# A change to a kernel

A Trainium2 kernel in raw Bass. Each change is traced through the code before it is run; then its result is given, and at the end why.

## The inputs

From the reference program:

~~~python
D_MODEL = 1024
BATCH = 1
SEQ = 2048
DEPTH = 1
D_MIX = D_MODEL
HG_HEADS = 4
HG_DK = 128
HG_DV = 128
HG_WIDTH = HG_HEADS * HG_DV
HG_CHUNK = 64
AT_HEADS = 8
AT_HEAD_DIM = 64
AT_WIDTH = AT_HEADS * AT_HEAD_DIM
DILATED_PATTERNS = ((128, 1), (512, 4), (2048, 16))
ATT_BLOCK = 128
ROPE_THETA = 10000.0
NORM_EPS = 1e-6
IN_SPLITS = (HG_HEADS * HG_DK, HG_HEADS * HG_DK, HG_WIDTH, HG_WIDTH,
             AT_WIDTH, AT_WIDTH, AT_WIDTH, AT_WIDTH)
IN_COLS = sum(IN_SPLITS)
kernel_name = "hgrn2_dilated_attn_parallel_hybrid"
_drawn_inputs = setup_inputs
def setup_inputs(seed: int = 0) -> dict:
    key = jax.random.key(seed)
    ks = jax.random.split(key, 8)
    x = jax.random.normal(ks[0], (BATCH, SEQ, D_MODEL), jnp.float32)
    norm_w = 1.0 + 0.02 * jax.random.normal(ks[1], (DEPTH, D_MODEL), jnp.float32)
    w_in = jax.random.normal(ks[2], (DEPTH, D_MODEL, IN_COLS), jnp.float32) * D_MODEL ** -0.5
    hgrn_lb_logits = 0.5 * jax.random.normal(ks[3], (DEPTH + 1, HG_HEADS * HG_DK), jnp.float32)
    hg_norm_w = 1.0 + 0.02 * jax.random.normal(ks[4], (DEPTH, HG_HEADS * HG_DV), jnp.float32)
    w_out = jax.random.normal(ks[5], (DEPTH, D_MIX, D_MODEL), jnp.float32) * D_MIX ** -0.5
    final_norm_w = 1.0 + 0.02 * jax.random.normal(ks[6], (D_MODEL,), jnp.float32)
    return {"x": x, "norm_w": norm_w, "w_in": w_in, "hgrn_lb_logits": hgrn_lb_logits,
            "hg_norm_w": hg_norm_w, "w_out": w_out, "final_norm_w": final_norm_w}
def setup_inputs(seed=0):
    import zlib
    import numpy as np
    out = dict(_drawn_inputs(seed))
    spreads = {}
    factors = {'norm_w': 4.613, 'hgrn_lb_logits': 2.71, 'hg_norm_w': 7.514, 'final_norm_w': 2.738}
    for name, (base, spread) in spreads.items():
        noise = np.random.default_rng([zlib.crc32(name.encode()), seed]).standard_normal(out[name].shape)
        drawn = base * np.exp(spread * noise) if base else spread * noise
        out[name] = __import__('jax').numpy.asarray(drawn.astype(out[name].dtype))
    for name, factor in factors.items():
        out[name] = (out[name] * factor).astype(out[name].dtype)
    return out
~~~

## The kernel

This version passes the check below. Parts that the changes do not touch are left out, as marked.

~~~python
import itertools
from contextlib import ExitStack
import numpy as np
import concourse.bass as bass
from concourse import mybir
F32 = mybir.dt.float32
F32R = mybir.dt.float32r
I32 = mybir.dt.int32
ALU = mybir.AluOpType
ACT = mybir.ActivationFunctionType
P = 128
SEQ, D = 2048, 1024
KT_N = D // P
TILES = SEQ // P
HG_UNITS, AT_UNITS = 4, 4
DENSE = HG_UNITS
AT_BLOCKS = AT_UNITS * 4
AT_TILES = AT_UNITS * 16
HG_PIECES = 4 * (2 * HG_UNITS + 3)
GC = 256
PIECES = 4
X_SLOTS = 4
Q_SLOTS = 3
NEAR_SLOTS = 3
FAR_SLOTS = 6
AT_SLOTS = 3
MX_SLOTS = 4
BLOCKS = 4
BT = SEQ // BLOCKS
CH = BT // P
HD = 64
EPS = 1e-6
PARTS = 8
# ... lines 34 to 51 stand in the diff
        if n + 1 < AT_BLOCKS:
            groups += [("A", n + 1), ("B", n + 1)]
        groups.append(("Z", n))
    return [(kind, n, part) for kind, n in groups for part in range(PARTS)]
def filler_bank(kind, n):
    if n == 0 and kind != "Z":
        return 0 if kind == "A" else 7
    index = 3 * n + {"A": -1, "B": 0, "Z": 4}[kind]
# ... lines 60 to 64 left out
def far_runs(tile):
    runs, kk, many = [], 0, tile // CH % BLOCKS + 1
    while kk < many:
        run = min(many - kk, FAR_SLOTS - far_slot(tile, kk) % FAR_SLOTS)
# ... lines 69 to 72 left out
    return sum(len(far_runs(z)) for z in range(tile % 2, tile + 1, 2))
def build(nc, x, w_groups, w_units, w_out, norm_w, gate_g, lb_logits, final_w, rope, near_mask, far_mask, tri_masks, out):
    vg_dram = nc.dram_tensor("values_gates", (HG_UNITS, SEQ, GC), F32, kind="Internal").ap()
    v_dram = nc.dram_tensor("values", (2, SEQ, GC), F32, kind="Internal").ap()
    mixed_dram = nc.dram_tensor("mixed", (SEQ, D // 2), F32, kind="Internal").ap()
# ... lines 78 to 80 left out
    with ExitStack() as ctx:
# ... lines 82 to 84 left out
        def sem(name):
            return ctx.enter_context(nc.semaphore(name))
        bank = [ctx.enter_context(nc.psum_tensor(f"bank{i}", [P, 512], F32)) for i in range(8)]
        U_HI, U_LO, W_AT, STAGE, IDENT, SG, VG, ROOM_AT, NW = 0, 16384, 32768, 40960, 41984, 42112, 42368, 42880, 57040
        ROOM = NW - ROOM_AT
        u_hi = at("u_hi", U_HI, [KT_N, SEQ], F32R)
        u_lo = at("u_lo", U_LO, [KT_N, SEQ], F32R)
        w_hi = [at(f"w_hi{s}", W_AT + 4096 * s, [KT_N, GC], F32R) for s in range(2)]
        w_lo = [at(f"w_lo{s}", W_AT + 4096 * s + 2048, [KT_N, GC], F32R) for s in range(2)]
        stage = [at(f"stage{s}", STAGE + 512 * s, [2, GC]) for s in range(2)]
        ident = at("ident", IDENT, [P])
# ... lines 96 to 114 left out
        lb_all, omlb_all = r.take(HG_UNITS), r.take(HG_UNITS)
        lb, omlb = r.take(1), r.take(1)
        lb_in, lb_tmp = r.take(2, HG_UNITS), r.take(HG_UNITS)
        half_neg = r.take(16)
        g_all = r.take(HG_UNITS + 1, P)
        g_cur = r.take(P)
        qb, kb, fb, Ab, Rb, Vb = (r.take(BT) for _ in range(6))
        sgq, osq = r.take(BT), r.take(BT)
        base_k, base_q, lev8, lev16, lev32, lev64 = (r.take(BT) for _ in range(6))
        q_in = r.take(BT)
        st = r.take(CH, P)
        k_tok = r.take(CH, P)
        states = [r.take(CH, P) for _ in range(2)]
        tot = {h: r.take(BT // h) for h in (8, 16, 32, 64, 128)}
        vg_blk = [r.take(CH, GC) for _ in range(2)]
        ms_o, rs_o = r.take(CH), r.take(CH)
# ... lines 131 to 155 left out
        r1, _ = take("r1", [BT])
        t2, t2_at = take("t2", [BT])
        t3, _ = take("t3", [BT])
# ... lines 159 to 161 left out
        far_v, _ = take("far_v", [FAR_SLOTS, P])
        near_v, _ = take("near_v", [NEAR_SLOTS, P])
        p_far, _ = take("p_far", [2, BT])
        far_m, _ = take("far_m", [BT])
        gate, _ = take("gate", [BT])
# ... lines 167 to 170 left out
        w16, _ = take("w16", [2, 2, CH])
# ... lines 172 to 201 left out
        lo_done, vz_ready, sig_done = sem("lo_done"), sem("vz_ready"), sem("sig_done")
        gate_done, gated, vg_stored0 = sem("gate_done"), sem("gated"), sem("vg_stored0")
        vg_stored1, q_ready, f_ready = sem("vg_stored1"), sem("q_ready"), sem("f_ready")
        sq_done, f_read, q_read = sem("sq_done"), sem("f_read"), sem("q_read")
        fk_ready, lev_ready, lev_mm = sem("fk_ready"), sem("lev_ready"), sem("lev_mm")
        lev_read, kt_mm, kt_read = sem("lev_read"), sem("kt_mm"), sem("kt_read")
        u_mm, st_ready, o_mm = sem("u_mm"), sem("st_ready"), sem("o_mm")
        osq_done, rs_done, out_done0 = sem("osq_done"), sem("rs_done"), sem("out_done0")
# ... lines 210 to 215 stand in the diff
        z_done, roped, qk_hi = sem("z_done"), sem("roped"), sem("qk_hi")
        qk_lo, ks_landed, tab_landed = sem("qk_lo"), sem("ks_landed"), sem("tab_landed")
# ... lines 218 to 239 left out
        vg_stored = [vg_stored0, vg_stored1]
        vg_loaded = [vg_loaded0, vg_loaded1]
        out_stored = [out_stored0, out_stored1]
        fill = filler_parts()
        AHEAD = 12
# ... lines 245 to 268 left out
        def vz_bank(t, beside):
            return {"prologue": (bank[7], bank[0]), "hgrn": (bank[7], bank[4]), "dense": (bank[1], bank[2])}[beside][t % 2]
# ... lines 271 to 276 left out
        def _(sp):
            def after(semaphore, value):
                sp.wait_ge(semaphore, value)
                if not isinstance(value, int):
                    sp.sem_inc(passed_sp, 1)
            def load_piece(n, i):
                if not (isinstance(n, int) and 4 * n + i < 2):
                    after(lo_done, n * 4 + (i - 1))
                sp.dma_start(stage[i % 2][:, :, :],
                             w_groups[bass.ds(n, 1), :, 2 * i:2 * i + 2, :].rearrange("a p k c -> (a p) k c"))\
                    .then_inc(w_landed[i % 2], 16)
            def phase1_store(U, t, values=False):
                if values:
                    after(sig_done, U * 16 + (t + 1))
                    sp.dma_start(v_dram[U - HG_UNITS, t * P:(t + 1) * P, :], vg_tile[t % 2][:, :]).then_inc(vg_stored[t % 2], 16)
                    return
                after(gated, U * 16 + (t + 1))
                sp.dma_start(vg_dram[bass.ds(U, 1), t * P:(t + 1) * P, :].rearrange("a t c -> (a t) c"),
                             vg_tile[t % 2][:, :]).then_inc(vg_stored[t % 2], 16)
# ... lines 296 to 305 left out
            sp.dma_start(lb_in, lb_logits).then_inc(lb_landed, 16)
            sp.dma_start(g_all, gate_g).then_inc(g_landed, 16)
            load_x(2)
            load_piece(0, 2)
            load_x(3)
            load_piece(0, 3)
            sp.dma_start(tri, tri_masks).then_inc(tri_landed, 16)
# ... lines 313 to 357 stand in the diff
                sp.dma_start(xr[t % MX_SLOTS][:, :], x[t * P:(t + 1) * P, :]).then_inc(xr_landed[t % MX_SLOTS], 16)
            def load_attended(t):
                sp.dma_start(at_in[t % AT_SLOTS][:, :, :],
                             at_dram.rearrange("(k p) s -> p k s", k=4)[:, :, t * P:(t + 1) * P]).then_inc(at_landed[t % AT_SLOTS], 16)
            def store_output(n):
                v, b = divmod(n, BLOCKS)
                sp.dma_start(at_dram[v * P:(v + 1) * P, b * BT:(b + 1) * BT], wide[:, 0, :]).then_inc(comb_stored, 16)
# ... lines 365 to 370 left out
            def load_near(T):
                v, t = divmod(T, TILES)
                src = v_dram[v // 2, t * P:(t + 1) * P, (v % 2) * P:(v % 2 + 1) * P]
# ... lines 374 to 514 left out
            for t in range(TILES - MX_SLOTS, TILES):
                after(fin_done, t + 1)
                sp.dma_start(out[t * P:(t + 1) * P, :], hh[t % 2][:, :]).then_inc(fin_stored[t % 2], 16)
            after(fin_stored[0], TILES // 2 * 16)
# ... lines 519 to 542 stand in the diff
                pe.wait_ge(xn_done, t + 1)
                if t >= 2:
                    pe.wait_ge(un_done, t - 1)
                for k in range(KT_N):
# ... lines 547 to 550 left out
            x_transposes(1)
            for t in range(TILES):
# ... lines 553 to 617 stand in the diff
                if part == 0:
                    if kind == "A":
                        pe.wait_ge(lo_done, HG_PIECES - 4 if v == 0 else unit_pieces(v)[2])
# ... lines 621 to 635 left out
                sl = slice(b * BT, (b + 1) * BT)
# ... lines 637 to 651 left out
            def output_matmuls(t, half, k):
# ... lines 653 to 672 left out
                yield last
            out_fill = [(t, half, k) for t, half in ((0, 0), (0, 1), (1, 0)) for k in range(KT_N)]
            def between(T, first, many):
                if T <= AT_TILES - 4:
# ... lines 677 to 685 stand in the diff
                    pe.wait_ge(z_done, AT_BLOCKS - 1)
                elif t == 1:
                    pe.wait_ge(z_done, AT_BLOCKS)
                elif t < 4:
# ... lines 690 to 695 left out
            pe.wait_ge(q_read, HG_UNITS * 4 + ONE)
            pe.wait_ge(sig_done, HG_UNITS * 16 + 16)
            for kind in "AB":
# ... lines 699 to 705 stand in the diff
                v, t = divmod(T, TILES)
                own = ks[h][:, :]
                if t == 0:
                    return bass.AP(tensor=own.tensor, offset=own.offset, ap=[own.ap[0], [P, CH], [1, 32]])
# ... lines 710 to 824 left out
        def _(act):
            def split_hi(n, i, slot):
                act.wait_ge(w_landed[i % 2], n * 32 + 16 * (i // 2 + 1))
                nc.scalar.copy(w_hi[slot][:, 2 * i:2 * i + 2, :], stage[i % 2][:, :, :]).then_inc(hi_done, 1)
            def split_unit_hi(piece):
                hi, _, raw = dst_of(piece)
                act.wait_ge(w_landed[piece % 2], 16 * (piece // 2 + 1))
                nc.scalar.copy(hi, raw).then_inc(hi_done, 1)
            def phase1_tile(U, t, beside):
                vz = vz_bank(t, beside)
                act.wait_ge(vz_ready, U * 16 + (t + 1))
                if not (isinstance(U, int) and U == 0 and t < 2):
                    act.wait_ge(vg_stored[t % 2], U * 128 + 16 * (t // 2))
                if isinstance(U, int) and U >= HG_UNITS:
                    nc.scalar.copy(vg_tile[t % 2][:, :], vz[:, 0:GC]).then_inc(sig_done, 1)
# ... lines 840 to 849 stand in the diff
                    if step >= 1:
                        act.wait_ge(xsq_done, step)
                    nc.scalar.activation(xsq, xt[step % X_SLOTS], ACT.Square,
                                         accum_out=ss[:, step:step + 1]).then_inc(xsq_done, 1)
                t = step - 2
                if 0 <= t < TILES:
                    act.wait_ge(un_done, t + 1)
                    nc.scalar.copy(u_hi[:, :, t * P:(t + 1) * P], un[t % 2]).then_inc(uhi_done, 1)
                if step < 3:
                    for i in ((0,), (1, 2), (3,))[step]:
                        split_hi(0, i, 0)
                if step == 3:
                    act.wait_ge(lb_step, 2)
# ... lines 863 to 903 stand in the diff
                nc.scalar.copy(turned[0][:, 0, :], r1[:, :])
                nc.scalar.copy(turned[1][:, 0, :], t3[:, :]).then_inc(qk_hi, 1)
            act.wait_ge(vz_ready, (DENSE + 1) * 16)
# ... lines 907 to 909 left out
                phase1_tile(DENSE + 1, t, "dense")
# ... lines 911 to 1016 left out
        def _(pool):
            def split_lo(n, i, slot):
                pool.wait_ge(hi_done, n * 4 + (i + 1))
                nc.gpsimd.tensor_tensor(w_lo[slot][:, 2 * i:2 * i + 2, :], stage[i % 2][:, :, :],
                                        w_hi[slot][:, 2 * i:2 * i + 2, :].bitcast(F32), ALU.subtract)\
                    .then_inc(lo_done, 1)
            def split_unit_lo(piece):
                hi, lo, raw = dst_of(piece)
                pool.wait_ge(hi_done, piece + 1)
                nc.gpsimd.tensor_tensor(lo, raw, hi.bitcast(F32), ALU.subtract).then_inc(lo_done, 1)
            def phase1_tile(U, t, beside):
                z = vg_tile[t % 2][:, P:GC]
                if not (isinstance(U, int) and U >= HG_UNITS):
                    pool.wait_ge(sig_done, U * 16 + (t + 1))
# ... lines 1031 to 1038 stand in the diff
            nc.gpsimd.affine_select(out=ident[:, :], in_=ident[:, :], compare_op=ALU.not_equal, fill=1.0,
                                    base=0, pattern=[[-1, P]], channel_multiplier=1).then_inc(const_ready, 1)
            own = 2
            for step in range(TILES + 4):
# ... lines 1043 to 1053 left out
                if step == 3:
                    pool.wait_ge(g_landed, 16)
                    nc.gpsimd.tensor_copy(g_cur, g_all[:, 0, :]).then_inc(pool_step, 1)
                    own += 1
# ... lines 1058 to 1095 stand in the diff
                return ap.rearrange("p (m c) -> p c m", c=CH)
            def keys_first(n, pieces):
                pool.wait_ge(lo_done, pieces)
# ... lines 1099 to 1163 left out
        def _(dve):
            count = [0]
            def tick(ins):
                count[0] += 1
                ins.then_inc(dve_step, 1)
                return count[0]
            def settle(upto=None):
                dve.wait_ge(dve_step, upto or count[0])
            def restart():
                settle()
                dve.sem_clear(dve_step)
                count[0] = 0
# ... lines 1176 to 1221 left out
            dve.sem_inc(lev_read, 2)
            def halves(ap, h):
                v_ = ap.rearrange("p (n s h) -> p n s h", s=2, h=h)
                return v_[:, :, 0, :], v_[:, :, 1, :]
            def bc(t_ap, side, h):
# ... lines 1227 to 1235 stand in the diff
                    elif kind == "L":
                        dve.wait_ge(fk_ready, u * 4 + (b + 1 + ONE))
                        dve.wait_ge(q_read, u * 4 + (b + 1 + ONE))
                        dve.wait_ge(lev_mm, u * 20 + (5 * b + 1))
# ... lines 1240 to 1276 left out
                        for l, (h, lev) in enumerate(((8, lev8), (16, lev16), (32, lev32), (64, lev64))):
                            dve.wait_ge(lev_mm, u * 20 + (5 * b + l + 2))
# ... lines 1279 to 1291 stand in the diff
                            k_scaled = tick(tt(k0, k0, bc(tot[h], 1, h)))
                            settle(q_copied)
                            if h < 64:
                                q_scaled = tick(tt(q1, q1, bc(tot[h], 0, h)))
                            else:
                                dve.wait_ge(o_mm, u * 4 + (b + ONE))
# ... lines 1298 to 1302 left out
                    elif kind == "M":
# ... lines 1304 to 1306 left out
                        for l in range(LEVELS):
# ... lines 1308 to 1311 left out
                            src = bank[2 + l % 2][:, :].rearrange("p (c t) -> p c t", c=CH)
                            half = bank[2 + l % 2][:, 0:BT // 2].rearrange("p (c t) -> p c t", c=CH)
                            if l == 0:
                                last = nc.vector.copy_predicated(st, tri[:, l:l + 1, :].to_broadcast([P, CH, P]), src)
                            elif l < 3:
                                h = 4 << l
                                sel = tri[:, l:l + 1, 0:P // 2].to_broadcast([P, CH, P // 2])
                                into = st.rearrange("p c (n s h) -> p c n s h", s=2, h=h)[:, :, :, 1, :]
                                last = nc.vector.copy_predicated(into, sel.rearrange("p c (n h) -> p c n h", h=h),
# ... lines 1321 to 1327 stand in the diff
                        dve.wait_ge(u_mm, u * 4 + (b + 1 + ONE))
                        for c in range(CH):
                            if b == BLOCKS - 1 and c == CH - 1:
# ... lines 1331 to 1339 left out
                        dve.sem_inc(st_ready, 1)
                    elif kind == "Z":
                        dve.wait_ge(rs_done, u * 4 + (b + 1 + ONE))
                        for c in range(CH):
                            last = (nc.vector.scalar_tensor_tensor(
                                out=vg_blk[b % 2][:, c, P:GC], in0=bank[6][:, c * P:(c + 1) * P],
# ... lines 1346 to 1353 stand in the diff
                dve.wait_ge(a_ready, n + 1)
                dve.wait_ge(tab_landed, 16 * (n + 1))
# ... lines 1356 to 1473 left out
                    nc.vector.scalar_tensor_tensor(out=gate_of(n), in0=gate_of(n), scalar=1.0, in1=bank[filler_bank("Z", n)][:, :],
                                                   op0=ALU.add, op1=ALU.mult).then_inc(z_done, 1)
# ... lines 1476 to 1512 left out
    half = HD // 2
# ... lines 1514 to 1521 left out
    step = qi + (CH - 1) * P - np.arange(BT)[None, :]
# ... lines 1523 to 1528 left out
        later = pairs.reshape(P, P // (2 * h), 2, h)[:, :, 1, :].reshape(P, P // 2)
# ... lines 1530 to 1538 left out
    for U in range(HG_UNITS):
# ... lines 1540 to 1571 left out
~~~

## The check

Each version is built for the chip and then run in the instruction-level simulator with its race detector on. The run must end, and the outputs must be finite and agree with the reference within bounds. A version can fail by a data race, a semaphore race, a deadlock, NaN or inf, wrong values, a read of memory that it has not written, or a refusal by the build. The simulator fills memory that was never written with NaN and refuses most reads of bytes that still belong to an earlier tile. The race detector takes semaphore waits and drains, with what follows from them, as order. Queue order serves between TensorE's matmuls and transposes, except in the row-tile case below; on another engine it does not order a compute instruction's write after an earlier compute instruction's read, whatever the distance. It also counts as data races, when nothing orders them, two engines on one PSUM bank and 32-partition quadrant, reads included; two matmuls from different row tiles of one tiling mode into one bank and quadrant; and two Pool instructions in which different Q7 cores both read or both write the same 16 partitions, the cores being counted from each operand's start partition. A wait on an engine's compute instruction covers its earlier compute instructions. Most reads of SBUF or PSUM bytes last written under another tensor's name are refused, padding included.

## Change 1, to the kernel above

~~~diff
--- before.py
+++ after.py
@@ -34,18 +34,43 @@
 LEVELS = 5
 MASKED = -1e30
 ONE = 1
-HG_STEPS = ([("P", 0), ("K", 0), ("L", 0), ("P", 1)] + [("T", t) for t in range(5)]
-            + [("M", 0), ("K", 1), ("L", 1), ("P", 2), ("O", 0), ("T", 5), ("T", 6)]
-            + [("M", 1), ("Z", 0), ("K", 2), ("L", 2), ("P", 3), ("O", 1), ("T", 7), ("T", 8)]
-            + [("M", 2), ("Z", 1), ("K", 3), ("L", 3), ("T", 9), ("O", 2)] + [("T", t) for t in range(10, 15)]
-            + [("M", 3), ("Z", 2), ("T", 15), ("O", 3), ("Z", 3)])
-SPLIT_AT = {"prologue": (1, 4, 7, 10), "hgrn": (8, 10, 11, 13)}
-def tiles_before(kind, b):
-    return sum(k == "T" for k, _ in HG_STEPS[:HG_STEPS.index((kind, b))])
-def odd_before(kind, b):
-    return tiles_before(kind, b) // 2 * 2
-def blocks_before(kind, tile):
-    return sum(k == kind for k, _ in HG_STEPS[:HG_STEPS.index(("T", tile))])
+HG_BLOCKS = HG_UNITS * BLOCKS
+HG_TILES = ((3, 3, 3, 3), (4, 4, 4, 4), (4, 4, 4, 4), (2, 2, 6, 6))
+SPLIT_AT = (1, 4, 7, 10)
+def hg_steps():
+    steps = [("N", 0, 0), ("G", 0, 0), ("G", 0, 1), ("P", 0, 0)] + [("V", 0, i) for i in range(2)]
+    steps += [("G", 0, 2), ("G", 0, 3), ("K", 0, 0), ("L", 0, 0), ("P", 0, 1)]
+    steps += [("V", 0, 2), ("V", 0, 3)] + [("T", 0, t) for t in range(4)]
+    for n in range(HG_BLOCKS):
+        u, b = divmod(n, BLOCKS)
+        tile = sum(HG_TILES[u][:b]) + (4 if u == 0 else 0)
+        tiles = [("T", u, tile + i) for i in range(HG_TILES[u][b])]
+        steps.append(("M", u, b))
+        if n + 1 < HG_BLOCKS:
+            steps += [("K", *divmod(n + 1, BLOCKS)), ("L", *divmod(n + 1, BLOCKS))]
+        if b == 0 and u > 0:
+            steps += [("V", u, 2), ("V", u, 3)]
+        if n + 2 < HG_BLOCKS:
+            steps.append(("P", *divmod(n + 2, BLOCKS)))
+        else:
+            steps += tiles[:2]
+            tiles = tiles[2:]
+        if b == 1:
+            steps += [("H", u, 0), ("H", u, 1)]
+        steps.append(("O", u, b))
+        if b == 1:
+            steps += [("W", u, 0), ("W", u, 1), tiles[0], ("H", u, 2), ("W", u, 2), tiles[1], ("H", u, 3), ("W", u, 3)]
+            tiles = tiles[2:]
+        if b == BLOCKS - 1 and u + 1 < HG_UNITS:
+            steps += [("G", u + 1, 0), ("G", u + 1, 1)] + tiles + [("N", u + 1, 0)]
+            steps += [("V", u + 1, 0), ("V", u + 1, 1), ("G", u + 1, 2), ("G", u + 1, 3)]
+        else:
+            steps += tiles
+        steps.append(("Z", u, b))
+    return steps
+HG_STEPS = hg_steps()
+def steps_before(kind, step):
+    return sum(k == kind for k, _, _ in HG_STEPS[:HG_STEPS.index(step)])
 def filler_parts():
     groups = []
     for n in range(AT_BLOCKS):
@@ -210,6 +235,7 @@
         out_done1, vg_loaded0, vg_loaded1 = sem("out_done1"), sem("vg_loaded0"), sem("vg_loaded1")
         out_stored0, out_stored1, cur_ready = sem("out_stored0"), sem("out_stored1"), sem("cur_ready")
         passed_sp, passed_dve, passed_pool = sem("passed_sp"), sem("passed_dve"), sem("passed_pool")
+        lb_cur = sem("lb_cur")
         rs_half, dve_step, pool_step = sem("rs_half"), sem("dve_step"), sem("pool_step")
         a_ready, b_ready, z_ready = sem("a_ready"), sem("b_ready"), sem("z_ready")
         a_read, b_read, th_done = sem("a_read"), sem("b_read"), sem("th_done")
@@ -313,45 +339,38 @@
             for step in range(TILES + 5):
                 if step >= 5:
                     phase1_store(0, step - 5)
-                if step - 3 in SPLIT_AT["prologue"]:
-                    load_piece(1, SPLIT_AT["prologue"].index(step - 3))
+                if step - 3 in SPLIT_AT:
+                    load_piece(1, SPLIT_AT.index(step - 3))
                 if step + X_SLOTS < TILES:
                     after(xn_done, step + 1)
                     load_x(step + X_SLOTS)
-            def hg_unit(u, last):
-                def load_vg(b):
-                    if b == 0:
-                        after(vg_stored[0], u * 128 + 128)
-                        after(vg_stored[1], u * 128 + 128)
-                    after(out_stored[b % 2], u * 32 + (16 * (b // 2) + ONE))
-                    src = vg_dram[bass.ds(u, 1), b * BT:(b + 1) * BT, :]
-                    sp.dma_start(vg_blk[b % 2], src.rearrange("a (c t) n -> (a t) c n", c=CH))\
-                        .then_inc(vg_loaded[b % 2], 16)
-                for kind, i in HG_STEPS:
-                    if kind == "P":
-                        if i == 0:
-                            load_piece(2 * u + 2, 0)
-                            load_piece(2 * u + 2, 1)
-                            load_vg(0)
-                            load_piece(2 * u + 2, 2)
-                            load_piece(2 * u + 2, 3)
-                            load_vg(1)
-                    elif kind == "Z":
-                        after((out_done0, out_done1)[i % 2], u * 2 + (i // 2 + 1 + ONE))
-                        dst = mixed_dram[i * BT:(i + 1) * BT, bass.ds(u * P, P)]
-                        sp.dma_start(dst.rearrange("(c t) n -> t c n", c=CH), vg_blk[i % 2][:, :, P:GC])\
-                            .then_inc(out_stored[i % 2], 16)
-                        if i < 2:
-                            load_vg(i + 2)
-                    elif kind == "T":
-                        if i in SPLIT_AT["hgrn"]:
-                            load_piece(2 * u + 3, SPLIT_AT["hgrn"].index(i))
-                        phase1_store(u + 1, i, last)
-                        if last and i == TILES - 1:
-                            load_piece(2 * DENSE + 2, 0)
-                            load_piece(2 * DENSE + 2, 1)
-            for u in range(HG_UNITS):
-                hg_unit(u, u == HG_UNITS - 1)
+            def load_vg(u, b):
+                for z in range(2):
+                    after(vg_stored[z], u * 128 + 32 * (b + 1))
+                after(out_stored[b % 2], u * 32 + (16 * (b // 2) + ONE))
+                sp.dma_start(vg_blk[b % 2], vg_dram[u, b * BT:(b + 1) * BT, :].rearrange("(c t) n -> t c n", c=CH))\
+                    .then_inc(vg_loaded[b % 2], 16)
+            for kind, u, i in HG_STEPS:
+                if kind == "N" and u == 0:
+                    load_vg(0, 0)
+                    load_vg(0, 1)
+                elif kind == "G":
+                    load_piece(2 * u + 2, i)
+                elif kind == "H":
+                    load_piece(2 * u + 3, i)
+                elif kind == "Z":
+                    after((out_done0, out_done1)[i % 2], u * 2 + (i // 2 + 1 + ONE))
+                    dst = mixed_dram[i * BT:(i + 1) * BT, u * P:(u + 1) * P]
+                    sp.dma_start(dst.rearrange("(c t) n -> t c n", c=CH), vg_blk[i % 2][:, :, P:GC])\
+                        .then_inc(out_stored[i % 2], 16)
+                    n = BLOCKS * u + i + 2
+                    if n < HG_BLOCKS:
+                        load_vg(*divmod(n, BLOCKS))
+                elif kind == "T":
+                    phase1_store(u + 1, i, u == HG_UNITS - 1)
+                    if u == HG_UNITS - 1 and i == TILES - 1:
+                        load_piece(2 * DENSE + 2, 0)
+                        load_piece(2 * DENSE + 2, 1)
             def load_mixed(t):
                 sp.dma_start(mx[t % MX_SLOTS][:, :], mixed_dram[t * P:(t + 1) * P, :]).then_inc(mx_landed[t % MX_SLOTS], 16)
             def load_residual(t):
@@ -519,24 +538,28 @@
             after(fin_stored[1], TILES // 2 * 16)
         @block.tensor
         def _(pe):
-            def split_matmuls(dst, lhs_hi, lhs_lo, rhs_hi, rhs_lo, tiles=range(KT_N)):
-                for k in tiles:
-                    nc.tensor.matmul(dst, lhs_hi(k), rhs_hi(k), start=(k == 0), stop=False)
-                    nc.tensor.matmul(dst, lhs_hi(k), rhs_lo(k), start=False, stop=False)
+            def split_matmuls(dst, lhs_hi, lhs_lo, rhs_hi, rhs_lo, done):
+                for k in range(KT_N):
+                    yield nc.tensor.matmul(dst, lhs_hi(k), rhs_hi(k), start=(k == 0), stop=False)
+                    yield nc.tensor.matmul(dst, lhs_hi(k), rhs_lo(k), start=False, stop=False)
                     last = nc.tensor.matmul(dst, lhs_lo(k), rhs_hi(k), start=False, stop=(k == KT_N - 1))
-                return last
+                    if k == KT_N - 1:
+                        last.then_inc(done, 1)
+                    yield last
+            def run(matmuls):
+                for _ in matmuls:
+                    pass
             def phase1_tile(U, t, beside):
                 if t == 0:
                     pe.wait_ge(lo_done, U * 8 + 4)
                 if t >= 2:
                     pe.wait_ge(sig_done, U * 16 + (t - 1))
                 if beside == "hgrn" and t % 2:
-                    pe.wait_ge(kt_read, U * 4 + (blocks_before("M", t) - BLOCKS + ONE))
+                    pe.wait_ge(kt_read, steps_before("M", ("T", U - 1, t)) + ONE)
                 sl = slice(t * P, (t + 1) * P)
-                last = split_matmuls(vz_bank(t, beside)[:, 0:GC],
-                                     lambda k: u_hi[:, k, sl], lambda k: u_lo[:, k, sl],
-                                     lambda k: w_hi[0][:, k, :], lambda k: w_lo[0][:, k, :])
-                last.then_inc(vz_ready, 1)
+                yield from split_matmuls(vz_bank(t, beside)[:, 0:GC],
+                                         lambda k: u_hi[:, k, sl], lambda k: u_lo[:, k, sl],
+                                         lambda k: w_hi[0][:, k, :], lambda k: w_lo[0][:, k, :], vz_ready)
             pe.wait_ge(const_ready, 16 + 1)
             pe.sem_inc(lev_mm, LEVELS)
             def x_transposes(t):
@@ -553,65 +576,86 @@
                 if t + 2 < TILES:
                     x_transposes(t + 2)
                 pe.wait_ge(ulo_done, t + 1)
-                phase1_tile(0, t, "prologue")
+                run(phase1_tile(0, t, "prologue"))
             level_ops = [(base_k, base_q), (lev8, lev8), (lev16, lev16), (lev32, lev32), (lev64, lev64)]
-            def hg_unit(u):
-                for kind, b in HG_STEPS:
-                    if kind == "P":
-                        if b == 0:
-                            pe.wait_ge(lo_done, u * 8 + 8)
-                            pe.wait_ge(sig_done, u * 16 + 16)
-                        sl = slice(b * BT, (b + 1) * BT)
-                        pe.wait_ge(q_read, u * 4 + (b + ONE))
-                        split_matmuls(bank[0][:, :], lambda k: w_hi[1][:, k, 0:P], lambda k: w_lo[1][:, k, 0:P],
-                                      lambda k: u_hi[:, k, sl], lambda k: u_lo[:, k, sl]).then_inc(q_ready, 1)
-                        pe.wait_ge(f_read, u * 4 + (b + ONE))
-                        last = split_matmuls(bank[1][:, :], lambda k: w_hi[1][:, k, P:GC], lambda k: w_lo[1][:, k, P:GC],
-                                             lambda k: u_hi[:, k, sl], lambda k: u_lo[:, k, sl])
-                        last.then_inc(f_ready, 1)
-                    elif kind == "M":
-                        pe.wait_ge(lev_ready, u * 4 + (b + 1 + ONE))
-                        pe.wait_ge(kt_read, u * 4 + (b + ONE))
-                        pe.wait_ge(sig_done, u * 16 + (16 + odd_before("M", b)))
-                        for c in range(CH):
-                            last = nc.tensor.transpose(bank[4][:, c * P:(c + 1) * P], kb[:, c * P:(c + 1) * P], ident[:, :])
-                        last.then_inc(kt_mm, 1)
-                        for l, (ka, qa) in enumerate(level_ops):
-                            pe.wait_ge(lev_read, u * (4 * LEVELS) + (b * LEVELS + l + 1))
-                            for c in range(CH):
-                                if 0 < l < LEVELS - 1:
-                                    later = qa[:, c * P:(c + 1) * P].rearrange("p (n s h) -> p n s h", s=2, h=4 << l)[:, :, 1, :]
-                                    last = nc.tensor.matmul(bank[2 + l % 2][:, c * P // 2:(c + 1) * P // 2],
-                                                            ka[:, c * P:(c + 1) * P], later, start=True, stop=True)
-                                elif l == 0:
-                                    last = nc.tensor.matmul(bank[2 + l % 2][:, c * P:(c + 1) * P], ka[:, c * P:(c + 1) * P],
-                                                            qa[:, c * P:(c + 1) * P], start=True, stop=True)
-                                else:
-                                    last = nc.tensor.matmul(bank[2 + l % 2][0:64, c * P + 64:(c + 1) * P],
-                                                            ka[:, c * P:c * P + 64], qa[:, c * P + 64:(c + 1) * P],
-                                                            start=True, stop=True)
-                            last.then_inc(lev_mm, 1)
-                        pe.wait_ge(kt_read, u * 4 + (b + 1 + ONE))
-                        pe.wait_ge(vg_loaded[b % 2], u * 32 + 16 * (b // 2 + 1))
-                        pe.wait_ge(st_ready, u * 4 + (b + ONE))
-                        for c in range(CH):
-                            last = nc.tensor.matmul(bank[5][:, c * P:(c + 1) * P], k_tok[:, c, :], vg_blk[b % 2][:, c, 0:P],
+            COMPACT = 3
+            def queries(u, b):
+                if b == 0:
+                    pe.wait_ge(lo_done, u * 8 + 8)
+                    if u == 0:
+                        pe.wait_ge(sig_done, TILES)
+                sl = slice(b * BT, (b + 1) * BT)
+                pe.wait_ge(q_read, u * 4 + (b + ONE))
+                yield from split_matmuls(bank[0][:, :], lambda k: w_hi[1][:, k, 0:P], lambda k: w_lo[1][:, k, 0:P],
+                                         lambda k: u_hi[:, k, sl], lambda k: u_lo[:, k, sl], q_ready)
+            def forgets(u, b):
+                sl = slice(b * BT, (b + 1) * BT)
+                pe.wait_ge(f_read, u * 4 + (b + ONE))
+                yield from split_matmuls(bank[1][:, :], lambda k: w_hi[1][:, k, P:GC], lambda k: w_lo[1][:, k, P:GC],
+                                         lambda k: u_hi[:, k, sl], lambda k: u_lo[:, k, sl], f_ready)
+            def scan_block(u, b, beside, many):
+                pe.wait_ge(lev_ready, u * 4 + (b + 1 + ONE))
+                pe.wait_ge(kt_read, u * 4 + (b + ONE))
+                pe.wait_ge(sig_done, TILES + steps_before("T", ("M", u, b)) // 2 * 2)
+                for c in range(CH):
+                    last = nc.tensor.transpose(bank[4][:, c * P:(c + 1) * P], kb[:, c * P:(c + 1) * P], ident[:, :])
+                last.then_inc(kt_mm, 1)
+                for l, (ka, qa) in enumerate(level_ops):
+                    pe.wait_ge(lev_read, u * (4 * LEVELS) + (b * LEVELS + l + 1))
+                    for c in range(CH):
+                        if l == COMPACT:
+                            last = nc.tensor.matmul(bank[2 + l % 2][0:64, c * 64:(c + 1) * 64], ka[:, c * P:c * P + 64],
+                                                    qa[:, c * P + 64:(c + 1) * P], start=True, stop=True)
+                        elif 0 < l < LEVELS - 1:
+                            later = qa[:, c * P:(c + 1) * P].rearrange("p (n s h) -> p n s h", s=2, h=4 << l)[:, :, 1, :]
+                            last = nc.tensor.matmul(bank[2 + l % 2][:, c * P // 2:(c + 1) * P // 2],
+                                                    ka[:, c * P:(c + 1) * P], later, start=True, stop=True)
+                        elif l == 0:
+                            last = nc.tensor.matmul(bank[2 + l % 2][:, c * P:(c + 1) * P], ka[:, c * P:(c + 1) * P],
+                                                    qa[:, c * P:(c + 1) * P], start=True, stop=True)
+                        else:
+                            last = nc.tensor.matmul(bank[2 + l % 2][0:64, c * P + 64:(c + 1) * P],
+                                                    ka[:, c * P:c * P + 64], qa[:, c * P + 64:(c + 1) * P],
                                                     start=True, stop=True)
-                        last.then_inc(u_mm, 1)
-                    elif kind == "O":
-                        pe.wait_ge(st_ready, u * 4 + (b + 1 + ONE))
-                        pe.wait_ge(out_done0, u * 2 + (b + 1) // 2 + ONE)
-                        pe.wait_ge(out_done1, u * 2 + (b // 2 + ONE))
-                        for c in range(CH):
-                            nc.tensor.matmul(bank[6][:, c * P:(c + 1) * P], st[:, c, :], vg_blk[b % 2][:, c, 0:P],
-                                             start=True, stop=False)
-                            last = nc.tensor.matmul(bank[6][:, c * P:(c + 1) * P], q_in[:, c * P:(c + 1) * P],
-                                                    states[b % 2][:, c, :], start=False, stop=True)
-                        last.then_inc(o_mm, 1)
-                    elif kind == "T":
-                        phase1_tile(u + 1, b, "hgrn")
-            for u in range(HG_UNITS):
-                hg_unit(u)
+                    last.then_inc(lev_mm, 1)
+                    run(itertools.islice(beside, many))
+                pe.wait_ge(kt_read, u * 4 + (b + 1 + ONE))
+                pe.wait_ge(vg_loaded[b % 2], u * 32 + 16 * (b // 2 + 1))
+                pe.wait_ge(st_ready, u * 4 + (b + ONE))
+                for c in range(CH):
+                    last = nc.tensor.matmul(bank[5][:, c * P:(c + 1) * P], k_tok[:, c, :], vg_blk[b % 2][:, c, 0:P],
+                                            start=True, stop=True)
+                last.then_inc(u_mm, 1)
+                run(beside)
+            def read_out(u, b):
+                pe.wait_ge(st_ready, u * 4 + (b + 1 + ONE))
+                pe.wait_ge(out_done0, u * 2 + (b + 1) // 2 + ONE)
+                pe.wait_ge(out_done1, u * 2 + (b // 2 + ONE))
+                for c in range(CH):
+                    nc.tensor.matmul(bank[6][:, c * P:(c + 1) * P], st[:, c, :], vg_blk[b % 2][:, c, 0:P],
+                                     start=True, stop=False)
+                    last = nc.tensor.matmul(bank[6][:, c * P:(c + 1) * P], q_in[:, c * P:(c + 1) * P],
+                                            states[b % 2][:, c, :], start=False, stop=True)
+                last.then_inc(o_mm, 1)
+            def value_tile(u, t):
+                yield from phase1_tile(u + 1, t, "hgrn")
+            started = set()
+            for at_, (kind, u, b) in enumerate(HG_STEPS):
+                if kind == "P":
+                    if (u, b) not in started:
+                        run(queries(u, b))
+                    run(forgets(u, b))
+                elif kind == "M":
+                    after_it = next((k, v, z) for k, v, z in HG_STEPS[at_ + 1:] if k in "PT")
+                    started.add(after_it[1:])
+                    if after_it[0] == "P":
+                        scan_block(u, b, queries(*after_it[1:]), 3)
+                    else:
+                        scan_block(u, b, value_tile(*after_it[1:]), 5)
+                elif kind == "O":
+                    read_out(u, b)
+                elif kind == "T" and (u, b) not in started:
+                    run(value_tile(u, b))
             def filler_matmuls(kind, n, part):
                 v, b = divmod(n, BLOCKS)
                 bk = bank[filler_bank(kind, n)]
@@ -677,9 +721,6 @@
                     return itertools.chain.from_iterable(filler_matmuls(*f) for f in fillers(T, first, many))
                 at_ = 6 * (T - (AT_TILES - 3)) + first - 2
                 return itertools.chain.from_iterable(output_matmuls(*f) for f in out_fill[max(at_, 0):at_ + many])
-            def run(matmuls):
-                for _ in matmuls:
-                    pass
             def mixed_transposes(t):
                 pe.wait_ge(mx_landed[t % MX_SLOTS], 16 * (t // MX_SLOTS + 1))
                 if t == 0:
@@ -699,7 +740,7 @@
                 for part in range(PARTS):
                     filler(kind, 0, part)
             for t in range(TILES):
-                phase1_tile(DENSE + 1, t, "dense")
+                run(phase1_tile(DENSE + 1, t, "dense"))
             for kind, n, part in fill[0:AHEAD]:
                 filler(kind, n, part)
             def key_tiles(h, T):
@@ -840,10 +881,8 @@
                 else:
                     nc.scalar.copy(vg_tile[t % 2][:, :], vz[:, 0:GC])
                     nc.scalar.activation(sg_tile[t % 2][:, :], vz[:, P:GC], ACT.Sigmoid).then_inc(sig_done, 1)
-                if t in SPLIT_AT.get(beside, ()):
-                    if beside == "hgrn":
-                        act.wait_ge(f_ready, U * 4)
-                    split_hi(2 * U + 1, SPLIT_AT[beside].index(t), 1)
+                if beside == "prologue" and t in SPLIT_AT:
+                    split_hi(1, SPLIT_AT.index(t), 1)
             for step in range(TILES + 4):
                 if step < TILES:
                     act.wait_ge(x_landed[step % X_SLOTS], 16 * (step // X_SLOTS + 1))
@@ -863,41 +902,39 @@
                     nc.scalar.activation(lb_in, lb_in, ACT.Exp).then_inc(lb_step, 1)
                 if step >= 4:
                     phase1_tile(0, step - 4, "prologue")
-            def hg_unit(u):
-                for kind, b in HG_STEPS:
-                    if kind == "P":
-                        if b == 0:
-                            act.wait_ge(vz_ready, u * 16 + 16)
-                            for i in (0, 1):
-                                split_hi(2 * u + 2, i, 0)
-                        act.wait_ge(q_ready, u * 4 + (b + 1))
-                        act.wait_ge(q_read, u * 4 + (b + ONE))
-                        nc.scalar.activation(sgq, bank[0][:, :], ACT.Sigmoid).then_inc(sq_done, 1)
-                        if b == 0:
-                            for i in (2, 3):
-                                split_hi(2 * u + 2, i, 0)
-                    elif kind == "K":
-                        act.wait_ge(f_ready, u * 4 + (b + 1))
-                        act.wait_ge(lev_ready, u * 4 + (b + ONE))
-                        act.wait_ge(kt_mm, u * 4 + (b + ONE))
-                        nc.scalar.activation(fb, bank[1][:, :], ACT.Sigmoid)
-                        nc.scalar.activation(kb, bank[1][:, :], ACT.Sigmoid, scale=-1.0).then_inc(f_read, 1)
-                    elif kind == "M":
-                        act.wait_ge(kt_mm, u * 4 + (b + 1 + ONE))
-                        act.wait_ge(u_mm, u * 4 + (b + ONE))
-                        nc.scalar.copy(k_tok.rearrange("p c k -> p (c k)"), bank[4][:, :]).then_inc(kt_read, 1)
-                    elif kind == "O":
-                        act.wait_ge(o_mm, u * 4 + (b + 1 + ONE))
-                        act.wait_ge(osq_done, u * 4 + (b + ONE))
-                        act.wait_ge(rs_done, u * 4 + (b + ONE))
-                        for c in range(CH):
-                            last = nc.scalar.activation(osq[:, c * P:(c + 1) * P], bank[6][:, c * P:(c + 1) * P],
-                                                        ACT.Square, accum_out=ms_o[:, c:c + 1])
-                        last.then_inc(osq_done, 1)
-                    elif kind == "T":
-                        phase1_tile(u + 1, b, "hgrn")
-            for u in range(HG_UNITS):
-                hg_unit(u)
+            for kind, u, b in HG_STEPS:
+                if kind == "V":
+                    if b == 0:
+                        act.wait_ge(vz_ready, u * 16 + 16)
+                    split_hi(2 * u + 2, b, 0)
+                elif kind == "W":
+                    if b == 0:
+                        act.wait_ge(f_ready, u * 4 + 4)
+                    split_hi(2 * u + 3, b, 1)
+                elif kind == "P":
+                    act.wait_ge(q_ready, u * 4 + (b + 1))
+                    act.wait_ge(q_read, u * 4 + (b + ONE))
+                    nc.scalar.activation(sgq, bank[0][:, :], ACT.Sigmoid).then_inc(sq_done, 1)
+                elif kind == "K":
+                    act.wait_ge(f_ready, u * 4 + (b + 1))
+                    act.wait_ge(lev_ready, u * 4 + (b + ONE))
+                    act.wait_ge(kt_mm, u * 4 + (b + ONE))
+                    nc.scalar.activation(fb, bank[1][:, :], ACT.Sigmoid)
+                    nc.scalar.activation(kb, bank[1][:, :], ACT.Sigmoid, scale=-1.0).then_inc(f_read, 1)
+                elif kind == "M":
+                    act.wait_ge(kt_mm, u * 4 + (b + 1 + ONE))
+                    act.wait_ge(u_mm, u * 4 + (b + ONE))
+                    nc.scalar.copy(k_tok.rearrange("p c k -> p (c k)"), bank[4][:, :]).then_inc(kt_read, 1)
+                elif kind == "O":
+                    act.wait_ge(o_mm, u * 4 + (b + 1 + ONE))
+                    act.wait_ge(osq_done, u * 4 + (b + ONE))
+                    act.wait_ge(rs_done, u * 4 + (b + ONE))
+                    for c in range(CH):
+                        last = nc.scalar.activation(osq[:, c * P:(c + 1) * P], bank[6][:, c * P:(c + 1) * P],
+                                                    ACT.Square, accum_out=ms_o[:, c:c + 1])
+                    last.then_inc(osq_done, 1)
+                elif kind == "T":
+                    phase1_tile(u + 1, b, "hgrn")
             def queries_keys_hi(n):
                 act.wait_ge(roped, n + 1)
                 act.wait_ge(k_second, n + 1)
@@ -1031,8 +1068,8 @@
                     nc.gpsimd.tensor_tensor(z, z, sg_tile[t % 2][:, :], ALU.mult).then_inc(gate_done, 1)
                     pool.wait_ge(gate_done, U * 16 + (t + 1))
                     nc.gpsimd.tensor_tensor(z, z, g_cur, ALU.mult).then_inc(gated, 1)
-                if t in SPLIT_AT[beside]:
-                    split_lo(2 * U + 1, SPLIT_AT[beside].index(t), 1)
+                if beside == "prologue" and t in SPLIT_AT:
+                    split_lo(1, SPLIT_AT.index(t), 1)
             nc.gpsimd.memset(ident[:, :], 0.0).then_inc(pool_step, 1)
             nc.gpsimd.memset(half_neg, -0.5).then_inc(pool_step, 1)
             pool.wait_ge(pool_step, 2)
@@ -1058,38 +1095,37 @@
                 if step >= 4:
                     phase1_tile(0, step - 4, "prologue")
             pool.wait_ge(lb_ready, 1)
-            def hg_unit(u):
-                for kind, b in HG_STEPS:
-                    if kind == "P":
-                        if b == 0:
-                            pool.wait_ge(fk_ready, u * 4 + ONE)
-                            pool.wait_ge(gated, u * 16 + 16)
-                            nc.gpsimd.tensor_copy(lb, lb_all[:, bass.ds(u, 1)])
-                            nc.gpsimd.tensor_copy(omlb, omlb_all[:, bass.ds(u, 1)])
-                            nc.gpsimd.tensor_copy(g_cur, g_all[:, bass.ds(u + 1, 1), :].rearrange("p a b -> p (a b)"))\
-                                .then_inc(cur_ready, 1)
-                            pool.wait_ge(cur_ready, u + 1)
-                            for i in range(PIECES):
-                                split_lo(2 * u + 2, i, 0)
-                    elif kind == "K":
-                        pool.wait_ge(f_read, u * 4 + (b + 1 + ONE))
-                        pool.sem_inc(passed_pool, 1)
-                        nc.gpsimd.tensor_scalar(fb, fb, omlb[:, 0:1], lb[:, 0:1], ALU.mult, ALU.add)
-                        nc.gpsimd.tensor_scalar(kb, kb, omlb[:, 0:1], None, ALU.mult).then_inc(fk_ready, 1)
-                    elif kind == "O":
-                        pool.wait_ge(osq_done, u * 4 + (b + 1 + ONE))
-                        if b % 2 == 0:
-                            pool.wait_ge(out_done1, u * 2 + (b // 2 + ONE))
-                        else:
-                            pool.wait_ge(out_done0, u * 2 + (b + 1) // 2 + ONE)
-                        pool.sem_inc(passed_pool, 1)
-                        nc.gpsimd.tensor_scalar(rs_o, ms_o, 1.0 / P, EPS, ALU.mult, ALU.add).then_inc(rs_half, 1)
-                        pool.wait_ge(rs_half, u * 4 + (b + 1))
-                        nc.gpsimd.tensor_tensor(rs_o, rs_o, half_neg[:, 0:CH], ALU.pow).then_inc(rs_done, 1)
-                    elif kind == "T":
-                        phase1_tile(u + 1, b, "hgrn")
-            for u in range(HG_UNITS):
-                hg_unit(u)
+            for kind, u, b in HG_STEPS:
+                if kind == "N":
+                    pool.wait_ge(gated, u * 16 + 16)
+                    nc.gpsimd.tensor_copy(g_cur, g_all[:, u + 1, :]).then_inc(cur_ready, 1)
+                    pool.wait_ge(cur_ready, u + 1)
+                elif kind == "V":
+                    split_lo(2 * u + 2, b, 0)
+                elif kind == "W":
+                    split_lo(2 * u + 3, b, 1)
+                elif kind == "K":
+                    if b == 0:
+                        pool.wait_ge(fk_ready, u * 4 + ONE)
+                        nc.gpsimd.tensor_copy(lb, lb_all[:, u:u + 1])
+                        nc.gpsimd.tensor_copy(omlb, omlb_all[:, u:u + 1]).then_inc(lb_cur, 1)
+                        pool.wait_ge(lb_cur, u + 1)
+                    pool.wait_ge(f_read, u * 4 + (b + 1 + ONE))
+                    pool.sem_inc(passed_pool, 1)
+                    nc.gpsimd.tensor_scalar(fb, fb, omlb[:, 0:1], lb[:, 0:1], ALU.mult, ALU.add)
+                    nc.gpsimd.tensor_scalar(kb, kb, omlb[:, 0:1], None, ALU.mult).then_inc(fk_ready, 1)
+                elif kind == "O":
+                    pool.wait_ge(osq_done, u * 4 + (b + 1 + ONE))
+                    if b % 2 == 0:
+                        pool.wait_ge(out_done1, u * 2 + (b // 2 + ONE))
+                    else:
+                        pool.wait_ge(out_done0, u * 2 + (b + 1) // 2 + ONE)
+                    pool.sem_inc(passed_pool, 1)
+                    nc.gpsimd.tensor_scalar(rs_o, ms_o, 1.0 / P, EPS, ALU.mult, ALU.add).then_inc(rs_half, 1)
+                    pool.wait_ge(rs_half, u * 4 + (b + 1))
+                    nc.gpsimd.tensor_tensor(rs_o, rs_o, half_neg[:, 0:CH], ALU.pow).then_inc(rs_done, 1)
+                elif kind == "T":
+                    phase1_tile(u + 1, b, "hgrn")
             for i in range(4):
                 split_lo(2 * DENSE + 2, i, 0)
             def classes(ap):
@@ -1227,9 +1263,11 @@
                 v_ = t_ap.rearrange("p (n s) -> p n s", s=2)[:, :, side]
                 return v_[:, :, None].to_broadcast([P, v_.shape[1], h])
             restart()
-            def hg_unit(u):
-                for kind, b in HG_STEPS:
-                    if kind == "P":
+            def hg_part():
+                for kind, u, b in HG_STEPS:
+                    if kind == "N" and u > 0:
+                        restart()
+                    elif kind == "P":
                         dve.wait_ge(sq_done, u * 4 + (b + 1))
                         settle()
                         tt(qb, bank[0][:, :], sgq).then_inc(q_read, 1)
@@ -1279,13 +1317,17 @@
                             if l == 0:
                                 settle()
                                 k_scaled = q_scaled = count[0]
-                            l0, l1 = halves(lev, h)
+                            if h == 32:
+                                l0, l1 = (lev.rearrange("p (c s n h) -> p c s n h", s=2, n=2, h=h)[:, :, z] for z in range(2))
+                            else:
+                                l0, l1 = halves(lev, h)
                             q0, q1 = halves(qb, h)
                             k0, k1 = halves(kb, h)
                             settle(k_scaled)
-                            k_copied = tick(nc.vector.tensor_copy(l0, k0))
+                            to_copy = [z.rearrange("p (c n) h -> p c n h", n=2) if h == 32 else z for z in (k0, q1)]
+                            k_copied = tick(nc.vector.tensor_copy(l0, to_copy[0]))
                             settle(q_scaled)
-                            q_copied = tick(nc.vector.tensor_copy(l1, q1))
+                            q_copied = tick(nc.vector.tensor_copy(l1, to_copy[1]))
                             pair = tot[h].rearrange("p (n s) -> p n s", s=2)
                             tick(tt(tot[2 * h], pair[:, :, 0], pair[:, :, 1]))
                             settle(k_copied)
@@ -1321,7 +1363,7 @@
                                                                  half.rearrange("p c (n h) -> p c n h", h=h))
                             elif l == 3:
                                 tick(nc.vector.tensor_copy(st[0:32, :, 32:64], half[0:32, :, 0:32]))
-                                last = nc.vector.tensor_copy(st[64:96, :, 96:128], half[64:96, :, 32:64])
+                                last = nc.vector.tensor_copy(st[64:96, :, 96:128], half[32:64, :, 32:64])
                             else:
                                 last = nc.vector.tensor_copy(st[0:64, :, 64:128], src[0:64, :, 64:128])
                             last.then_inc(lev_read, 1)
@@ -1346,8 +1388,7 @@
                                 scalar=rs_o[:, c:c + 1], in1=vg_blk[b % 2][:, c, P:GC], op0=ALU.mult, op1=ALU.mult))
                         last.then_inc((out_done0, out_done1)[b % 2], 1)
                 restart()
-            for u in range(HG_UNITS):
-                hg_unit(u)
+            hg_part()
             def classes(ap):
                 return ap.rearrange("p (m c) -> p c m", c=CH)
             def rope_a(n):
~~~

### Trace

1. Hunks in diff order.
 - Schedule: `HG_STEPS` becomes one list of (kind, unit, index) triples across all four units, with `HG_TILES`, `SPLIT_AT` and `steps_before`; kinds N, G, V, H and W are new.
 - Semaphore `lb_cur` is added.
 - SP: loads and stores follow the flat list; `load_vg(u, b)` waits per block on `vg_stored`.
 - PE: `split_matmuls` and `phase1_tile` become generators; `scan_block` interleaves a generator; a set `started` marks work already issued; level 3 matmuls write `bank[3][0:64]`.
 - PE later: `run` moves up; the dense tiles go through `run`.
 - ACT: V and W steps hold the weight splits for slots 0 and 1.
 - Pool: N copies `g_cur`; K at b = 0 copies `lb` and `omlb`.
 - DVE: one flat loop, `restart()` at N; compact `lev32` layout; the `st` copy reads `half[32:64]`.

2. Tile counts. Unit 0 issues four tiles before the block loop and 3+3+3+3 in it, which is 16. Units 1 and 2 issue 4·4 = 16. Unit 3 issues 2+2+6+6 = 16. No tile is missing from the list itself.

3. The list by hand. Before the loop: N(0,0), G, P(0,0), V, G, K(0,0), L(0,0), P(0,1), V, T(0,0) to T(0,3). n=0: M(0,0), K(0,1), L(0,1), P(0,2), O(0,0), T(0,4) to T(0,6), Z. n=2: M(0,2), K(0,3), L(0,3), P(1,0), O(0,2), tiles, Z. n=3: M(0,3), K(1,0), L(1,0), P(1,1), O(0,3), G, tiles, N(1,0), V, G, Z. n=4: M(1,0), K(1,1), L(1,1), V(1,2), V(1,3), P(1,2), O(1,0), T(1,0), T(1,1), T(1,2), T(1,3), Z. In this list P carries a block index and T a tile index, both after the unit.

4. Are unit 1's query weights ready when P(1,0) is pulled into M(0,2)? `pe.wait_ge(lo_done, u * 8 + 8)` asks for 16. Pool's `lo_done` reaches 8 in the prologue, 12 with the V pieces and 16 with W(0,0) to W(0,3), which stand after O(0,1). W(0,0) on ACT waits `f_ready` >= 4, met by `forgets(0,3)` at P(0,3), earlier than W. This chain ends.

5. Can DVE's L(n+1), which waits `o_mm` for O(n), block PE? PE between M(n) and O(n) runs only P(n+2), whose `forgets` needs `f_read` from ACT's K(n+1), and K(n+1) needs `lev_ready` for block n and `kt_mm` for block n. Both are posted already. O(n) needs `st_ready`, posted in DVE's M(n), which precedes L(n+1). This closes on those waits.

6. The compact level. For h = 32, `lev.rearrange("p (c s n h) -> p c s n h", s=2, n=2, h=h)[:, :, z]` puts keys 0–31 and 64–95 in the first 64 columns of each chunk, queries 32–63 and 96–127 in the last 64. The matmul writes `bank[2 + l % 2][0:64, c * 64:(c + 1) * 64]`, with `l == COMPACT` = 3 pairing with `lev32`. Row 32–63 by column 32–63 is keys 64–95 by queries 96–127, and `st[64:96, :, 96:128]` takes `half[32:64, :, 32:64]`. The two operand shapes are 32 × 4 × 32, with one PSUM input. The values are the wanted ones, and every row read was written.

7. New Pool copies. `lb` and `omlb` are rewritten after `pool.wait_ge(fk_ready, u * 4 + ONE)`, which covers all earlier readers, and `pool.wait_ge(lb_cur, u + 1)` precedes their use. `g_cur` waits for `gated` >= 16u+16, and `cur_ready` precedes its next reader. Closed by those waits.

8. SP's per-block load. `load_vg(1, 0)` at Z(0,2) needs both `vg_stored` at 128+32 = 160, which are two stores per parity of tiles T(0,0) to T(0,3), issued earlier on SP. `out_stored` gates the slot. It ends.

9. Now `started` on PE. At each M: `after_it = next((k, v, z) for k, v, z in HG_STEPS[at_ + 1:] if k in "PT")`, then `started.add(after_it[1:])`. The kind is dropped. Both tests use the same set: `if (u, b) not in started: run(queries(u, b))` under P, and `elif kind == "T" and (u, b) not in started`. Can a P entry suppress a T with the same pair?

10. Unit 0: M(0,0) adds (0,2) and M(0,1) adds (0,3). T(0,2) and T(0,3) stand before M(0,0), when the set is empty, so they run. T(0,4) upward meet no P index. No harm in unit 0, and `vz_ready` reaches 16 + 16 = 32 after its tiles.

11. Unit 1: M(0,2) adds (1,0) from P(1,0), M(0,3) adds (1,1) from P(1,1), and M(1,0) adds (1,2) from P(1,2). In block n=4, PE meets T(1,0), T(1,1), T(1,2): all three pairs are in the set, though only queries were issued for them. Each is skipped, so no `phase1_tile(2, 0)`, `(2, 1)` or `(2, 2)` is issued and `vz_ready` stays at 32.

12. T(1,3): (1,3) is added only at M(1,1), so this tile runs. `phase1_tile(2, 3, "hgrn")` first waits `pe.wait_ge(sig_done, U * 16 + (t - 1))` = 32 + 2 = 34. `sig_done` stands at 32 from units 0 and 1 of the value tiles. The next increments come from ACT at T(1,0), where `act.wait_ge(vz_ready, U * 16 + (t + 1))` asks for 33. Only PE's tile matmuls raise `vz_ready`, and the next such instruction on PE stands behind the wait for 34.

13. Is PE brought that far without an earlier stop? M(1,0) waits `sig_done` >= 16 + 16//2·2 = 32, already met; P(1,2) finds its queries started and issues `forgets`; O(1,0) waits `st_ready` and the `out_done` pair. For O(1,0), `out_done1` needs 2 + 0 + ONE = 3, from the initial one and Z(0,1), Z(0,3); `out_done0` needs 2 + 0 + ONE = 3, likewise. ACT's O(1,0) follows PE's and then ACT arrives at T(1,0). Both engines reach their waits.

14. Odd value tiles share bank 4 with the key transposes. PE waits `kt_read` at `steps_before("M", ("T", U - 1, t)) + ONE` before such a tile, and `sig_done` before the next transposes, so ACT's reads are covered on both sides up to the stop.

15. Weighing. The compact layout, the weight chain, the Pool copies and the block loads close on their waits. The fault met first, on every schedule, is the shared set: PE stands at `sig_done` >= 34 with 32 reached, ACT at `vz_ready` >= 33 with 32 reached, each needing the other's next instruction. Some DVE and Pool lines are left out, but none of them can issue the skipped PE matmuls. The forecast is a hang in unit 1's first block.

Verdict before the run: it deadlocks (chance of passing: 3 in 100).

### Result

The version deadlocked.

~~~text
DeadlockException: Deadlock detected!
simulate(): machine quiescent with 13 timeline(s) still parked — deadlock:
  Core 0: ACT waits for PE, PE waits for ACT.
  Core 0: ACT is stuck at I-10688 (EventSemaphore, just before kernel.py:882): vz_ready (Sem119) is 32 and must be >= 33. PE I-2956 (Matmult, kernel.py:545) would add 1, but comes 24 instructions after I-2932, where PE is stuck; 53 more instructions would add to it.
  Core 0: PE is stuck at I-2932 (EventSemaphore, just before kernel.py:543): sig_done (Sem120) is 32 and must be >= 34. ACT I-10690 (Activation, kernel.py:883) would add 1, but comes 2 instructions after I-10688, where ACT is stuck; 63 more instructions would add to it.
  Core 0: SP is stuck at I
~~~

## Trying a fix

Steps 9 to 12 found this: started drops the kind, so three tiles are skipped. The message agrees: ACT parks at vz_ready 32, needing 33; PE parks at sig_done 32, needing 34. The key needs the kind at the add and at both tests.

~~~diff
--- before.py
+++ after.py
@@ -643,10 +643,10 @@
             for at_, (kind, u, b) in enumerate(HG_STEPS):
                 if kind == "P":
-                    if (u, b) not in started:
+                    if (kind, u, b) not in started:
                         run(queries(u, b))
                     run(forgets(u, b))
                 elif kind == "M":
                     after_it = next((k, v, z) for k, v, z in HG_STEPS[at_ + 1:] if k in "PT")
-                    started.add(after_it[1:])
+                    started.add(after_it)
                     if after_it[0] == "P":
                         scan_block(u, b, queries(*after_it[1:]), 3)
@@ -655,5 +655,5 @@
                 elif kind == "O":
                     read_out(u, b)
-                elif kind == "T" and (u, b) not in started:
+                elif kind == "T" and (kind, u, b) not in started:
                     run(value_tile(u, b))
             def filler_matmuls(kind, n, part):
~~~

With the kind in the key, a P entry suppresses only its own queries, and only T(3,4) and T(3,10) are skipped as tiles already run beside M(3,2) and M(3,3). Each unit then issues 16 tiles. The weight, bank and store waits recounted for later units also close. The risk is a fault past unit 1 that the hang hid, above all in the compact level or in a left-out line. Chance of passing: 77 in 100.

The patched version passed the check.

The pass confirms that keying the marks by kind ends the hang and that no second fault lay behind it in this check; the patched version was not run on a chip. The patch cures the fault, adds no wait and gives up no part of the change. The cause's "three tiles are skipped" holds up to the stop; further down the list, the old key would also match T(2,0) to T(2,2) and T(3,0) to T(3,3). No other printed place needs mending.

## Why change 1 failed

The deciding rule comes from the code: a mark that lets a step be skipped must name exactly the work that PE has issued, because each tile's `vz_ready` increment rests on that tile's matmuls. Before the change no such set existed, and PE ran the work of every T step unconditionally. A chip would hang too, because the Trainium skill's page "Debugging Trainium Hangs" names an unsatisfiable set of semaphore waits as a cause of hangs.

The trace in hindsight. The forecast was right; steps 9 to 12 decide the case and hold. In step 5, "runs only P(n+2)" does not hold for the last two blocks, n = 14 and 15, where the list places `tiles[:2]` before O(n); the patched version runs through these blocks and passes. Step 13's count of 3 for each `out_done` takes the initial increment from left-out lines; the stop position in the message bears it out. The doubts in steps 4, 5 and 8 are settled by the passing run, since the patched version keeps the weight chain, the compact layout, the Pool copies and the block loads unchanged. The trace named no second fault, and the check showed none.

To carry over. Where a schedule merges several kinds of step into one list and a set marks steps as already issued, check that the key tells the kinds apart, by running the trips in which a step follows a mark that another kind set under equal indices. Equal indices do no harm where the step stands before the mark, as T(0,2) and T(0,3) do here.
